# A change to a kernel

A Trainium2 kernel in Tile. Each change is traced through the code before it is run; then its result is given, and at the end why.

## The inputs

From the reference program:

~~~python
D_MODEL = 2048
BATCH = 1
SEQ = 256
DEPTH = 2
N_MIXERS = 3
HEAD_DIM = 64
ROPE_DIM = HEAD_DIM // 4
ROPE_THETA = 500000.0
NORM_EPS = 1e-5
A_HEADS = D_MODEL // HEAD_DIM
A_KV_HEADS = A_HEADS // 8
A_GROUP = A_HEADS // A_KV_HEADS
A_WIDTH = A_HEADS * HEAD_DIM
A_KV_WIDTH = A_KV_HEADS * HEAD_DIM
A_IN = 2 * A_WIDTH + 2 * A_KV_WIDTH
A_WINDOW = 128
A_QBLOCK = 128
B_HEADS = D_MODEL // HEAD_DIM
B_KV_GROUPS = 4
B_GROUP = B_HEADS // B_KV_GROUPS
B_WIDTH = B_HEADS * HEAD_DIM
B_KV_WIDTH = B_KV_GROUPS * HEAD_DIM
B_N_BRANCH = 3
B_IN = 2 * B_WIDTH + 6 * B_KV_WIDTH + B_N_BRANCH * B_HEADS
CMP_BLOCK = 32
CMP_STRIDE = 16
CMP_HIDDEN = 4 * HEAD_DIM
SLC_BLOCK = 64
SLC_TOPK = 16
B_WINDOW = 512
B_QBLOCK = 64
WIN_QBLOCK = 128
C_WIDTH = D_MODEL
C_IN = 4 * C_WIDTH
CONV_WIDTH = 3
N_A = (DEPTH + 2) // N_MIXERS
N_B = (DEPTH + 1) // N_MIXERS
N_C = DEPTH // N_MIXERS
kernel_name = "hybrid_swa_nsa_shortconv_trunk"
~~~

The reference program's inputs, by name, type and shape:

~~~text
x: float32 [1, 256, 2048]
positions: int32 [1, 256]
norm_w: float32 [2, 2048]
final_norm_w: float32 [2048]
a_w_in: float32 [1, 2048, 4608]
a_sinks: float32 [1, 32]
a_w_out: float32 [1, 2048, 2048]
b_w_in: float32 [1, 2048, 5728]
b_cmp_k_pos: float32 [1, 32, 64]
b_cmp_k_w1: float32 [1, 2048, 256]
b_cmp_k_w2: float32 [1, 256, 64]
b_cmp_v_pos: float32 [1, 32, 64]
b_cmp_v_w1: float32 [1, 2048, 256]
b_cmp_v_w2: float32 [1, 256, 64]
b_w_out: float32 [1, 2048, 2048]
c_w_in: float32 [0, 2048, 8192]
c_conv_w: float32 [0, 3, 2048]
c_w_out: float32 [0, 2048, 2048]
~~~

## The kernel

This version passes the check below. Parts that the changes do not touch are left out, as marked.

~~~python
import math
from collections import deque
from contextlib import ExitStack
import numpy as np
import concourse.bass as bass
import concourse.tile as tile
from concourse import mybir
from concourse._compat import with_exitstack
F32 = mybir.dt.float32
F32R = mybir.dt.float32r
I32 = mybir.dt.int32
AF = mybir.ActivationFunctionType
OP = mybir.AluOpType
AX = mybir.AxisListType
P = 128
D = 2048
KT = D // P
NT = 2
S = NT * P
NG = 4
HPG = 8
HD = 64
NB = 512
EPS = 1e-5
NEG = -3.0e38
FLOOR = -1.0e38
NC_CMP = 15
CH = 256
KEYS_B = 2 * S + 16
INV_FREQ = [1.0, 0.1939227432012558, 0.03760603070259094, 0.007292664609849453,
            0.0014142135623842478, 0.00027424818836152554, 5.3182957344688475e-05,
            1.0313385246263351e-05]
MAGIC = 12582912.0
TWO_PI = (6.28125, 0.0019350051879882812, 3.019916050561733e-07)
@with_exitstack
def trunk(ctx: ExitStack, tc: tile.TileContext, x, positions, norm_w, final_norm_w,
          a_w_in, a_sinks, a_w_out, b_w_in, kc_pos, kc_w1, kc_w2, vc_pos, vc_w1, vc_w2,
          b_w_out, consts, out):
    nc = tc.nc
    PE, ACT, DVE, POOL, SP = nc.tensor, nc.scalar, nc.vector, nc.gpsimd, nc.sync
    sb = ctx.enter_context(tc.tile_pool(name="sb", bufs=1))
    pp = ctx.enter_context(tc.tile_pool(name="pp", bufs=1, space=bass.MemoryType.PSUM))
    def acc_bank(name):
        return pp.tile([P, NB], F32, tag="acc", name=name, bufs=3)
    def s_bank(name):
        return pp.tile([P, NB], F32, tag="s", name=name, bufs=2)
    def t_bank(name, dt=F32):
        return pp.tile([P, 4, P], dt, tag="t", name=name, bufs=2)
    def dram(ap, off, pattern):
        return bass.AP(tensor=ap.tensor, offset=ap.offset + off, ap=pattern)
    def copy(out, in_, scale=1.0):
        ACT.activation(out, in_, AF.Copy, scale=scale)
    pos_i = sb.tile([P, NT], I32, name="pos_i")
    POOL.dma_start(pos_i, dram(positions, 0, [[1, P], [P, NT]]))
    cst = sb.tile([P, P + 8], F32, name="cst")
    SP.dma_start(cst, dram(consts, 0, [[CW, P], [1, P + 8]]))
    ident = cst[:, 0:P]
    xt = [sb.tile([P, D], F32, name=f"x{t}") for t in range(NT)]
    for h in range(2):
        for t in range(NT):
            SP.dma_start(xt[t][:, h * 1024:(h + 1) * 1024],
                         dram(x, t * P * D + h * 1024, [[D, P], [1, 1024]]))
        if h == 0:
            nw = sb.tile([32, 512], F32, tag="q32", name="nw", bufs=2)[:, 0:P]
            SP.dma_start(nw, dram(norm_w, 0, [[P, 32], [1, P]]))
    sinks = sb.tile([P, 32], F32, name="sinks")
    POOL.dma_start(sinks, dram(a_sinks, 0, [[0, P], [1, 32]]))
    identr = sb.tile([P, P], F32R, name="identr")
    DVE.tensor_copy(identr, ident)
    nhalf = sb.tile([P, 1], F32, name="nhalf")
    DVE.memset(nhalf, -0.5)
    posf = sb.tile([P, NT], F32, name="posf")
    DVE.tensor_copy(posf, pos_i)
    ang = sb.tile([P, NT, 8], F32, name="ang")
    for t in range(NT):
        DVE.tensor_scalar(ang[:, t], cst[:, P:P + 8], posf[:, t:t + 1], None, op0=OP.mult)
    red = sb.tile([P, 2, NT, 8], F32, name="red")
    rnd = sb.tile([P, 2, NT, 8], F32, name="rnd")
    for i, shift in enumerate((0.0, 0.25)):
        DVE.tensor_scalar(rnd[:, i], ang, 1.0 / (2.0 * math.pi), shift, op0=OP.mult, op1=OP.add)
        DVE.tensor_scalar(rnd[:, i], rnd[:, i], MAGIC, None, op0=OP.add)
        DVE.tensor_scalar(rnd[:, i], rnd[:, i], -MAGIC, None, op0=OP.add)
        src = ang
        for c in TWO_PI:
            DVE.scalar_tensor_tensor(red[:, i], rnd[:, i], -c, src, op0=OP.mult, op1=OP.add)
            src = red[:, i]
        if i:
            DVE.tensor_scalar(red[:, i], red[:, i], math.pi / 2, None, op0=OP.add)
    lim = float(np.nextafter(np.float32(math.pi), np.float32(0)))
    DVE.tensor_scalar(red, red, lim, -lim, op0=OP.min, op1=OP.max)
    cs = sb.tile([P, NT, 2, 8], F32, name="cs")
    sn = sb.tile([P, NT, 2, 8], F32, name="sn")
# ... lines 93 to 96 left out
    mask = sb.tile([P, 4, P], F32, name="mask")
    mask_c = sb.tile([P, NT, 16], F32, name="mask_c")
    for m in (mask, mask_c):
        POOL.memset(m, 0.0)
    for m in (mask[:, 0], mask[:, 2]):
        POOL.affine_select(out=m, in_=m, pattern=[[-1, P]], compare_op=OP.is_ge, fill=NEG,
                           base=0, channel_multiplier=1)
    POOL.affine_select(out=mask[:, 3], in_=mask[:, 3], pattern=[[1, P]], compare_op=OP.is_ge,
                       fill=NEG, base=-1, channel_multiplier=-1)
    for t in range(NT):
        POOL.affine_select(out=mask_c[:, t], in_=mask_c[:, t], pattern=[[-16, 16]],
                           compare_op=OP.is_ge, fill=NEG, base=P * t - 31, channel_multiplier=1)
    mflat = mask.rearrange("p a b -> p (a b)")
    nsink = sb.tile([P, 32], F32, name="nsink")
    DVE.tensor_scalar(nsink, sinks, -1.0, None, op0=OP.mult)
    gT = sb.tile([P, 32], F32, name="gT")
    tb = t_bank("nwT")
    PE.transpose(tb[:, 0, 0:32], nw, ident[0:32, 0:32])
    copy(gT, tb[:, 0, 0:32])
    urgent, queue = deque(), deque()
    state = {"credit": 0.0, "rate": 0.0}
    flags = set()
    def run_one():
        if urgent:
# ... lines 121 to 132 left out
    def background():
        state["credit"] = min(state["credit"] + state["rate"], 2 * state["rate"] + 200)
        while state["credit"] > 0:
            c = run_one()
            if c is None:
                state["credit"] = min(state["credit"], 0.0)
                return
            state["credit"] -= c
    def need(flag):
        while flag not in flags:
            c = run_one()
            assert c is not None, flag
    def new_hT():
        return (sb.tile([P, KT, S], F32R, tag="hT_hi", name="hT_hi"),
                sb.tile([P, KT, S], F32R, tag="hT_lo", name="hT_lo"))
    ssq = [sb.tile([P, NT, 4], F32, name=f"ssq{i}") for i in range(3)]
    rms = [sb.tile([P, NT], F32, name=f"r{i}") for i in range(3)]
    rq = [sb.tile([P, NT], F32, name=f"rq{i}") for i in range(2)]
    rh = [sb.tile([P, NT], F32, name=f"rh{i}") for i in range(2)]
    rbc = sb.tile([P, S], F32, name="rbc")
    def square(i, t, j):
        junk = sb.tile([P, NB], F32, tag="q32", name="junk", bufs=2)
        ACT.activation(junk, xt[t][:, j * NB:(j + 1) * NB], AF.Square, accum_out=ssq[i][:, t, j:j + 1])
    def rstd(i):
        ms = sb.tile([P, NT], F32, tag="ms", name="ms", bufs=2)
        DVE.tensor_reduce(ms, ssq[i], AX.X, OP.add)
        DVE.tensor_scalar(ms, ms, 1.0 / D, EPS, op0=OP.mult, op1=OP.add)
        POOL.tensor_tensor(out=rms[i], in0=ms, in1=nhalf.to_broadcast([P, NT]), op=OP.pow)
    def scales(i):
        rstd(i)
        DVE.tensor_scalar(rq[i], rms[i], HD ** -0.5, None, op0=OP.mult)
        DVE.tensor_scalar(rh[i], rms[i], 0.5, None, op0=OP.mult)
    def scale_rows(i):
        tb = t_bank("rbc")
        for t in range(NT):
            PE.transpose(tb[:, t, :], rh[i][:, t:t + 1].to_broadcast([P, P]), ident)
        copy(rbc, tb[:, 0:2, :].rearrange("p a b -> p (a b)"))
    def hT_col(i, hT, t, j):
        tb = t_bank("xT")
        for k in range(4):
            kt = 4 * j + k
            PE.transpose(tb[:, k, :], xt[t][:, kt * P:(kt + 1) * P], ident)
        for k in range(4):
            kt = 4 * j + k
            g = gT[:, i * KT + kt:i * KT + kt + 1]
            hi = hT[0][:, kt, t * P:(t + 1) * P]
            copy(hi, tb[:, k, :], scale=g)
            DVE.scalar_tensor_tensor(hT[1][:, kt, t * P:(t + 1) * P], tb[:, k, :], g, hi.bitcast(F32),
                                     op0=OP.mult, op1=OP.subtract)
    steps = []
    class Step:
        pass
    def load(st):
        raw = sb.tile([P, 1024], F32, tag="raw", name="raw", bufs=4)
        st.raw = raw
        st.dma(raw)
    def split(st):
        n = st.cols
        st.hi = sb.tile([P, 1024], F32R, tag="w_hi", name="w_hi", bufs=3)
        st.lo = sb.tile([P, 1024], F32R, tag="w_lo", name="w_lo", bufs=3)
        copy(st.hi[:, 0:n], st.raw[:, 0:n])
        DVE.tensor_sub(st.lo[:, 0:n], st.raw[:, 0:n], st.hi[:, 0:n])
    def w_dma(w, row0, nk, col0, ncol, width):
        def dma(raw):
            SP.dma_start(raw[:, 0:nk * ncol].rearrange("p (k n) -> p k n", k=nk),
                         dram(w, row0 * width + col0, [[width, P], [P * width, nk], [1, ncol]]))
        return dma
    def add_steps(w, width, col0, kind, act, post, before=None):
        blk = {}
        def mk(i):
            st = Step()
            st.cols = 1024
            st.dma = w_dma(w, i * 2 * P, 2, col0, NB, width)
            def half(b):
                if before:
                    before(i)
                hT = act()
                if i == 0:
                    blk[b] = acc_bank(f"acc{b}")
                ps = blk[b]
                for kk in range(2):
                    kt = 2 * i + kk
                    wh, wl = (w_[:, kk * NB:(kk + 1) * NB] for w_ in (st.hi, st.lo))
                    for pi, (ai, w_) in enumerate(((0, wh), (0, wl), (1, wh))):
                        first = kt == 0 and pi == 0
                        last = kt == KT - 1 and pi == 2
                        if kind == "tok":
                            PE.matmul(ps, hT[ai][:, kt, b * P:(b + 1) * P], w_, start=first, stop=last)
                        else:
                            for f in range(2):
                                fc = (2 * b + f) * P
                                PE.matmul(ps[:, f * S:(f + 1) * S], w_[:, fc:fc + P], hT[ai][:, kt, :],
                                          start=first and f == 0, stop=last, skip_group_check=True)
                if i == KT // 2 - 1:
                    post(b, ps)
            st.halves = [lambda: half(0), lambda: half(1)]
            return st
        for i in range(KT // 2):
            steps.append(mk(i))
    def rope(v, t, nh):
        tmp = sb.tile([P, 2, HPG, 16], F32, tag="rope", name="rope")
        a, b = tmp[:, 0, 0:nh, :], tmp[:, 1, 0:nh, :]
        def bc(tab, lo, n):
            return tab[:, t].rearrange("p a b -> p (a b)")[:, None, lo:lo + n].to_broadcast([P, nh, n])
        POOL.tensor_tensor(out=a, in0=v[:, :, 0:16], in1=bc(cs, 0, 16), op=OP.mult)
        POOL.tensor_tensor(out=b[:, :, 0:8], in0=v[:, :, 8:16], in1=bc(sn, 0, 8), op=OP.mult)
        POOL.tensor_tensor(out=b[:, :, 8:16], in0=v[:, :, 0:8], in1=bc(sn, 8, 8), op=OP.mult)
        POOL.tensor_tensor(out=v[:, :, 0:16], in0=a, in1=b, op=OP.add)
    qs = {}
    def post_q(layer, g):
        def post(t, ps):
            q32 = sb.tile([P, HPG, HD], F32, tag="q32", name="q32", bufs=2)
            copy(q32.rearrange("p h d -> p (h d)"), ps, scale=rq[layer][:, t:t + 1])
            rope(q32, t, HPG)
            s = sb.tile([P, HPG, 2, HD], F32R, tag="qs", name="qs", bufs=2)
            copy(s[:, :, 0, :], q32)
            DVE.tensor_sub(s[:, :, 1, :], q32, s[:, :, 0, :])
            qs[layer, g, t] = s
            flags.add(("q", layer, g, t))
        return post
    def q_transposed(layer, g, t):
        s = qs.pop((layer, g, t))
        qT = sb.tile([P, HPG, P], F32R, tag="qT", name="qT", bufs=2)
        for h in range(2):
            tb = t_bank("qT", F32R)
            for i in range(4):
                PE.transpose(tb[:, i, :], s[:, 4 * h + i].rearrange("p a d -> p (a d)"), identr)
            copy(qT[:, 4 * h:4 * h + 4, :], tb.bitcast(F32))
            yield 230.0
        return qT
    def key_stack(k32, n, name):
        s = sb.tile([P, 2, NG, 2, HD], F32R, tag="qs", name=name, bufs=2)
        src = k32[0:n, :, None, :].to_broadcast([n, NG, 2, HD])
        copy(s[0:n, 0], src)
        DVE.tensor_sub(s[0:n, 1], src, s[0:n, 0])
        return s
    def keys_to(kT, s, off):
        for hl in range(2):
            tb = t_bank("kT", F32R)
            for g in range(NG):
                PE.transpose(tb[:, g, :], s[:, hl, g].rearrange("p a d -> p (a d)"), identr)
            copy(kT[:, :, hl, off:off + P], tb.bitcast(F32))
            yield 230.0
    def post_kv(layer, kT, offs, vt):
        def post(t, ps):
            k32 = sb.tile([P, HPG, HD], F32, tag="q32", name="k32", bufs=2)[:, 0:NG]
            copy(k32.rearrange("p h d -> p (h d)"), ps[:, 0:256], scale=rms[layer][:, t:t + 1])
            DVE.tensor_scalar(vt()[:, t, :], ps[:, 256:512], rms[layer][:, t:t + 1], None, op0=OP.mult)
            rope(k32, t, NG)
            s = key_stack(k32, P, "kstack")
            urgent.append(keys_to(kT(), s, offs[t]))
        return post
    us = {}
    def post_z(layer, g):
        def post(b, ps):
            if b == 0:
                us[layer, g] = sb.tile([P, 4, S], F32, tag="u", name="u", bufs=2)
            u = us[layer, g][:, 2 * b:2 * b + 2, :]
            DVE.tensor_tensor(u, ps.rearrange("p (a b) -> p a b", a=2),
                              rbc[:, None, :].to_broadcast([P, 2, S]), op=OP.mult)
            th = sb.tile([P, 2, S], F32, tag="q32", name="th", bufs=2)
            ACT.activation(th, u, AF.Tanh)
            DVE.scalar_tensor_tensor(u, th, 1.0, u, op0=OP.add, op1=OP.mult)
            if b == 1:
                flags.add(("z", layer, g))
        return post
    def new_aT():
        return (sb.tile([P, KT, S], F32R, tag="aT_hi", name="aT_hi"),
                sb.tile([P, KT, S], F32R, tag="aT_lo", name="aT_lo"))
    def finalize(layer, g, t, pv, aT):
        while ("z", layer, g) not in flags:
            yield None
        u = us[layer, g][:, :, t * P:(t + 1) * P]
        DVE.tensor_tensor(u, u, pv, op=OP.mult)
        hi = aT[0][:, 4 * g:4 * g + 4, t * P:(t + 1) * P]
        copy(hi, u)
        DVE.tensor_sub(aT[1][:, 4 * g:4 * g + 4, t * P:(t + 1) * P], u, hi)
        flags.add(("a", layer, g, t))
        yield 0.0
    def evac(i, out, in_):
        if i % 2:
            DVE.tensor_copy(out, in_)
        else:
            copy(out, in_)
    def pt_tile():
        return sb.tile([P, 4, P], F32, tag="pt", name="pt", bufs=4)
    def pv_pair(pv, v, pts, first, last):
        for par in range(2):
            PE.matmul(pv[par * HD:(par + 1) * HD], v, pts[par], start=first, stop=last)
    def a_scores(g, t, kT, qT, par, sm, nm, den):
# ... lines 323 to 340 left out
        es = sb.tile([P, 4], F32, tag="es", name="es", bufs=2)
# ... lines 342 to 344 left out
        DVE.tensor_tensor(den, den, es, op=OP.add)
        DVE.reciprocal(den, den)
        POOL.tensor_tensor(out=sm[0][:, :, 0:n], in0=sm[0][:, :, 0:n],
                           in1=den[:, :, None].to_broadcast([P, 4, n]), op=OP.mult)
        yield 0.0
    def p_transposed(sms, br, off, k):
        pts = []
        for par in range(2):
            tb = t_bank("pT")
            for i in range(4):
                PE.transpose(tb[:, i, :], sms[par][br][:, i, off:off + P], ident)
            pt = pt_tile()
            evac(par + k, pt, tb)
            pts.append(pt)
            yield 440.0
        return pts
    def sm_tile():
        return sb.tile([P, 4, S], F32, tag="sm", name="sm", bufs=4)
    def pv_blocks(sms, blocks, pv, close):
        prev = None
        for k, (br, off, v) in enumerate(blocks):
            pts = yield from p_transposed(sms, br, off, k)
            if prev:
                pv_pair(pv, *prev, prev_first, False)
                yield 900.0
            prev, prev_first = (v, pts), k == 0
        pv_pair(pv, *prev, prev_first, close)
        yield 900.0
    def zip_pieces(a, b):
        live = [x_ for x_ in (a, b) if x_ is not None]
        while live:
            for x_ in list(live):
                try:
                    yield next(x_)
                except StopIteration:
                    live.remove(x_)
    def pv_bank():
        return pp.tile([P, 4, P], F32, tag="pv", name="pv", bufs=1)
    def a_front(g, t, kT, box):
        while ("q", 0, g, t) not in flags:
            yield None
        qT = yield from q_transposed(0, g, t)
        sms = []
        for par in range(2):
            sm = [sm_tile()]
            nm = sb.tile([P, 4], F32, tag="nm", name="nm", bufs=4)
            den = sb.tile([P, 4], F32, tag="den", name="den", bufs=4)
            yield from a_scores(g, t, kT, qT, par, sm, nm, den)
            sms.append(sm)
        box.append(sms)
    def a_back(g, t, vt, sms, aT):
        pv = pv_bank()
        gs = slice(g * HD, (g + 1) * HD)
        yield from pv_blocks(sms, [(0, i * P, vt[:, t - i, gs]) for i in range(t + 1)], pv, True)
        yield from finalize(0, g, t, pv, aT)
    def pipeline(units, front, back):
        prev = None
        for u in units + [None]:
            box = []
            fr = front(*u, box) if u else None
            bk = back(*prev[0], prev[1]) if prev else None
            yield from zip_pieces(fr, bk)
            prev = (u, box[0]) if u else None
    A_IN = a_w_in.shape[2]
    hT0 = new_hT()
    kTA = sb.tile([P, NG, 2, KEYS_B], F32R, tag="kT", name="kTA")
    vA = sb.tile([P, NT, NG * HD], F32, tag="va", name="vA")
    aTA = new_aT()
    def first_block(i):
        if i not in first_done:
            first_done.add(i)
            j = i // 2 + 1
            if j < 4:
                hT_col(0, hT0, i % 2, j)
            for t, jj in {0: [(0, 0), (0, 1)], 1: [(1, 0), (1, 1)], 2: [(0, 2), (0, 3)], 3: [(1, 2), (1, 3)]}.get(i, []):
                square(0, t, jj)
            if i == 4:
                scales(0)
            if i == 5:
                scale_rows(0)
    first_done = set()
    add_steps(a_w_in[0], A_IN, 2048, "tok", lambda: hT0,
              post_kv(0, lambda: kTA, (P, 0), lambda: vA), before=first_block)
    for g in range(NG):
        add_steps(a_w_in[0], A_IN, g * NB, "tok", lambda: hT0, post_q(0, g))
        add_steps(a_w_in[0], A_IN, 2560 + g * NB, "feat", lambda: hT0, post_z(0, g))
    nA = len(steps)
    hT1 = []
    def out_before(layer):
        def before(i):
            for t in range(NT):
                need(("a", layer, i // 2, t))
        return before
    def hT_gen(j):
        for t in range(NT):
            hT_col(1, hT1[0], t, j)
            yield 440.0
        flags.add(("hT", j))
        if j == 3:
            scales(1)
            yield 0.0
            scale_rows(1)
            yield 220.0
    def post_out_a(j):
        def post(t, ps):
            cols = slice(j * NB, (j + 1) * NB)
            DVE.tensor_tensor(xt[t][:, cols], ps, xt[t][:, cols], op=OP.add)
            square(1, t, j)
            if t == NT - 1:
                if not hT1:
                    hT1.append(new_hT())
                urgent.append(hT_gen(j))
        return post
    for j in range(4):
        add_steps(a_w_out[0], D, j * NB, "tok", lambda: aTA, post_out_a(j),
                  before=out_before(0) if j == 0 else None)
    nA_out = len(steps)
    B_IN = b_w_in.shape[2]
    hT_b = lambda: hT1[0]
    lay = {}
    def b_tiles():
        lay["kT"] = sb.tile([P, NG, 2, KEYS_B], F32R, tag="kT", name="kTB")
        lay["vs"] = sb.tile([P, NT, NG * HD], F32, tag="va", name="vs")
        lay["vw"] = sb.tile([P, NT, NG * HD], F32, tag="vw", name="vw")
        lay["kc"] = [room(NG * P).rearrange("p (g u) -> p g u", g=NG) for _ in range(2)]
        lay["vbd"] = sb.tile([P, NG, P], F32R, tag="vbd", name="vbd")
        lay["gate"] = sb.tile([P, NT, 3, 32], F32, tag="gate", name="gate")
        DVE.memset(lay["kT"][:, :, :, 271:272].bitcast(F32), 0.0)
        DVE.memset(lay["vbd"].bitcast(F32), 0.0)
    def kc_gen(t, s):
        for kind in range(2):
            tb = t_bank("kcT")
            for g in range(NG):
                PE.transpose(tb[:, g, :], s[:, kind * NG + g].rearrange("p a d -> p (a d)"), ident)
            for par in range(2):
                rows = slice(par * HD, (par + 1) * HD)
                evac(par, lay["kc"][kind][rows, :, t * HD:(t + 1) * HD], tb[rows, :, par::2])
            yield 440.0
        if t == NT - 1:
            for kind in range(2):
                yield from mlp_inputs(kind)
    def post_kc(t, ps):
        if t == 0:
            b_tiles()
        s = sb.tile([P, 2 * NG, 2, HD], F32, tag="qs", name="kcdup", bufs=2)
        DVE.tensor_scalar(s, ps.rearrange("p (a d) -> p a d", d=HD)[:, :, None, :].to_broadcast([P, 2 * NG, 2, HD]),
                          rms[1][:, t:t + 1], None, op0=OP.mult)
        urgent.append(kc_gen(t, s))
    mlp = {}
    POS = {0: kc_pos, 1: vc_pos}
    W1 = {0: kc_w1, 1: vc_w1}
    W2 = {0: kc_w2, 1: vc_w2}
    def room(n, rows=P):
        o = mlp["used"]
        mlp["used"] += n
        return mlp["room"][0:rows, o:o + n]
    def mlp_loads():
        mlp["X"] = sb.tile([P, KT * S], F32R, tag="aT_hi", name="X")
        mlp["room"] = sb.tile([P, KT * S], F32, tag="aT_lo", name="room")
        mlp["used"] = 0
        for kind in range(2):
            mlp["pos", kind] = room(P, KT)
            POOL.dma_start(mlp["pos", kind], dram(POS[kind], 0, [[P, KT], [1, P]]))
            mlp["w2", kind] = room(2 * HD).rearrange("p (a d) -> p a d", a=2)
            POOL.dma_start(mlp["w2", kind], dram(W2[kind], 0, [[HD, P], [P * HD, 2], [1, HD]]))
        mlp["fold"] = room(60, 122)
        POOL.dma_start(mlp["fold"], dram(consts, P + 8, [[CW, 122], [1, 60]]))
        mlp["sel"] = room(NG * HD, 60).rearrange("p (a d) -> p a d", a=NG)
        POOL.dma_start(mlp["sel"], dram(consts, P + 68, [[CW, 60], [HD, NG], [1, HD]]))
    def mlp_inputs(kind):
        tb = t_bank("posT")
        PE.transpose(tb[:, 0, 0:KT], mlp["pos", kind], ident[0:KT, 0:KT])
        X = mlp["X"][:, kind * 2048:kind * 2048 + KT * 122].rearrange("p (k m) -> p k m", k=KT)
        posT = tb[:, 0, 0:KT]
        copy(X[:, :, 60], posT)
        DVE.tensor_sub(X[:, :, 121], posT, X[:, :, 60])
        kcT = lay["kc"][kind]
        for g in range(NG):
            base = kcT[:, g, :]
            src = bass.AP(tensor=base.tensor, offset=base.offset, ap=[base.ap[0], [1, KT], [8, NC_CMP]])
            hi = X[:, :, g * NC_CMP:(g + 1) * NC_CMP]
            copy(hi, src)
            DVE.tensor_sub(X[:, :, 61 + g * NC_CMP:61 + (g + 1) * NC_CMP], src, hi)
            if g % 2:
                yield 60.0
        mlp["X", kind] = X
        flags.add(("X", kind))
        yield 0.0
    def mlp_tail(kind, ps):
        H = room(CH)
        copy(H[0:122], ps[0:122, 0:CH])
        yield 0.0
        tb = t_bank("hid")
        for ut in range(2):
            PE.matmul(tb[:, ut, 0:60], H[0:122, ut * P:(ut + 1) * P], mlp["fold"], start=True, stop=True)
        xg, x3 = (room(120).rearrange("p (a b) -> p a b", a=2) for _ in range(2))
        copy(xg, tb[:, 0:2, 0:60])
        DVE.tensor_tensor(x3, xg, xg, op=OP.mult)
        DVE.tensor_scalar(x3, x3, 0.044715, 1.0, op0=OP.mult, op1=OP.add)
        DVE.tensor_tensor(x3, x3, xg, op=OP.mult)
        ACT.activation(x3, x3, AF.Tanh, scale=math.sqrt(2.0 / math.pi))
        DVE.tensor_scalar(xg, xg, 0.5, None, op0=OP.mult)
        DVE.scalar_tensor_tensor(xg, x3, 1.0, xg, op0=OP.add, op1=OP.mult)
        yield 220.0
        yield 0.0
        tb = t_bank("cmp")
        for ut in range(2):
            PE.matmul(tb[0:60, 0, 0:HD], xg[:, ut, :], mlp["w2", kind][:, ut, :], start=ut == 0, stop=ut == 1)
        c32 = room(HD, 60)
        copy(c32, tb[0:60, 0, 0:HD])
        yield 220.0
        if kind == 0:
            s = sb.tile([P, 1024], F32R, tag="qs", name="cstack", bufs=2)[0:60, 0:256].rearrange(
                "p (a b d) -> p a b d", a=2, b=2)
            src = c32[:, None, :].to_broadcast([60, 2, HD])
            copy(s[:, 0], src)
            DVE.tensor_sub(s[:, 1], src, s[:, 0])
            yield 0.0
            tb = t_bank("ckT", F32R)
            for hl in range(2):
                PE.transpose(tb[:, hl, 0:60], s[:, hl].rearrange("p a d -> p (a d)"), identr[0:60, 0:60])
            for hl in range(2):
                copy(lay["kT"][:, :, hl, 256:271],
                     tb[:, hl, 0:60].bitcast(F32).rearrange("p (g c) -> p g c", g=NG))
            yield 110.0
            flags.add("kcmp")
        else:
            yield 0.0
            tb = t_bank("vsel")
            for g in range(NG):
                for b in range(2):
                    PE.matmul(tb[b * HD:(b + 1) * HD, g, 0:HD], mlp["sel"][:, g, :], c32, start=True, stop=True)
            vh = sb.tile([P, 1024], F32R, tag="qs", name="vh", bufs=2)[:, 0:256].rearrange("p (g d) -> p g d", g=NG)
            copy(vh, tb[:, :, 0:HD])
            for b in range(2):
                for hl in range(2):
                    rows = slice(b * HD + hl * 32, b * HD + hl * 32 + 32)
                    o = lay["vbd"][rows, :, b * HD:(b + 1) * HD]
                    if hl == 0:
                        copy(o, vh[rows].bitcast(F32))
                    else:
                        DVE.tensor_sub(o, tb[rows, :, 0:HD], vh[rows])
            yield 900.0
            flags.add("vcmp")
    def add_mlp(kind):
        box = {}
        def mk(i):
            st = Step()
            st.cols = 1024
            st.dma = w_dma(W1[kind][0], i * 4 * P, 4, 0, CH, CH)
            def half(b):
                if i == 0 and b == 0:
                    need(("X", kind))
                    box["ps"] = acc_bank("mlp")
                X = mlp["X", kind]
                ps = box["ps"]
                for kk in (2 * b, 2 * b + 1):
                    kt = 4 * i + kk
                    for pi, w_ in enumerate((st.hi, st.lo)):
                        PE.matmul(ps[0:122, 0:CH], X[:, kt, :], w_[:, kk * CH:(kk + 1) * CH],
                                  start=kt == 0 and pi == 0, stop=kt == KT - 1 and pi == 1)
                if i == 3 and b == 1:
                    urgent.append(mlp_tail(kind, ps))
            st.halves = [lambda: half(0), lambda: half(1)]
            return st
        for i in range(4):
            steps.append(mk(i))
    def gate_gen(g32):
        tb = t_bank("gate")
        for t in range(NT):
            PE.transpose(tb[:, t, 0:96], g32[:, t * P:(t + 1) * P], ident[0:96, 0:96])
        for t in range(NT):
            o = lay["gate"][:, t].rearrange("p a b -> p (a b)")
            ACT.activation(o, tb[:, t, 0:96], AF.Tanh, scale=rh[1][:, t:t + 1])
        DVE.tensor_scalar(lay["gate"], lay["gate"], 0.5, 0.5, op0=OP.mult, op1=OP.add)
        flags.add("gate")
        yield 220.0
    def add_gates():
        box = {}
# ... lines 624 to 627 left out
            def half(b):
                if i == 0 and b == 0:
                    box["ps"] = acc_bank("gates")
                ps, hT = box["ps"], hT_b()
                for kk in range(4 * b, 4 * b + 4):
                    kt = 8 * i + kk
                    wh, wl = (w_[:, kk * 96:(kk + 1) * 96] for w_ in (st.hi, st.lo))
                    for pi, (ai, w_) in enumerate(((0, wh), (0, wl), (1, wh))):
                        PE.matmul(ps[0:96, 0:S], w_, hT[ai][:, kt, :], start=kt == 0 and pi == 0,
                                  stop=kt == KT - 1 and pi == 2)
                if i == 1 and b == 1:
                    g32 = room(S, 96)
                    copy(g32, ps[0:96, 0:S])
                    urgent.append(gate_gen(g32))
# ... lines 642 to 645 left out
    def b_before(i):
        if i % 2 == 0:
            need(("hT", i // 2))
    def b_add(col, kind, post, before=None):
        add_steps(b_w_in[0], B_IN, col, kind, hT_b, post, before=before)
    aTB = []
# ... lines 652 to 699 left out
    def cmp_softmax(g, t, sc):
        mx = sb.tile([P, HPG], F32, tag="mx", name="mx")
        DVE.tensor_reduce(mx, sc, AX.X, OP.max)
        DVE.tensor_scalar(mx, mx, FLOOR, None, op0=OP.max)
# ... lines 704 to 709 left out
        POOL.tensor_tensor(out=sc, in0=sc, in1=mx[:, :, None].to_broadcast([P, HPG, 16]), op=OP.mult)
        pc = sb.tile([P, HPG, 2, 2, 16], F32R, tag="pc", name="pc")
        src = sc[:, :, None, :].to_broadcast([P, HPG, 2, 16])
# ... lines 713 to 715 left out
    def b_front(g, t, box):
        while ("q", 1, g, t) not in flags or "kcmp" not in flags or "gate" not in flags:
            yield None
        qT = yield from q_transposed(1, g, t)
        sms = []
        sc = sb.tile([P, HPG, 16], F32, tag="sc", name="sc", bufs=2)
        for par in range(2):
            sm = [sm_tile() for _ in range(2)]
            nm = sb.tile([P, 2, 4], F32, tag="nmb", name="nmb", bufs=4)
            den = sb.tile([P, 2, 4], F32, tag="denb", name="denb", bufs=4)
            yield from b_scores(g, t, qT, par, sm, nm, den, sc)
            sms.append(sm)
        pc = cmp_softmax(g, t, sc)
        yield 0.0
        box.append((sms, pc))
    def b_back(g, t, ctx_):
        sms, pc = ctx_
        if not aTB:
            aTB.append(new_aT())
        while "vcmp" not in flags:
            yield None
        gs = slice(g * HD, (g + 1) * HD)
        vs, vw = lay["vs"], lay["vw"]
        if t == 0:
            blocks = [(0, 0, vs[:, 0, gs]), (1, 0, vw[:, 0, gs])]
        else:
            blocks = [(0, 0, vs[:, 1, gs]), (0, P, vs[:, 0, gs]), (1, 0, vw[:, 0, gs]), (1, P, vw[:, 1, gs])]
        pv = pv_bank()
        yield from pv_blocks(sms, blocks, pv, False)
        tb = t_bank("pcT", F32R)
        for i in range(4):
            PE.transpose(tb[:, i, :], pc[:, 2 * i:2 * i + 2].rearrange("p a b c d -> p (a b c d)"), identr)
        pcT = sb.tile([P, 4, P], F32R, tag="pt", name="pcT", bufs=4)
        copy(pcT, tb.bitcast(F32))
        yield 230.0
        yield 0.0
        PE.matmul(pv.rearrange("p a b -> p (a b)"), lay["vbd"][:, g, :], pcT.rearrange("p a b -> p (a b)"),
                  start=False, stop=True)
        yield 220.0
        yield from finalize(1, g, t, pv, aTB[0])
    gf = {}
    def post_out_b(j):
        def post(t, ps):
            cols = slice(j * NB, (j + 1) * NB)
            if not gf:
                gf["t"] = sb.tile([P, KT * S], F32, tag="hT_hi", name="gf")[:, 0:D]
                POOL.dma_start(gf["t"], dram(final_norm_w, 0, [[0, P], [1, D]]))
            DVE.tensor_tensor(xt[t][:, cols], ps, xt[t][:, cols], op=OP.add)
            square(2, t, j)
            POOL.tensor_tensor(out=xt[t][:, cols], in0=xt[t][:, cols], in1=gf["t"][:, cols], op=OP.mult)
        return post
    for j in range(4):
        add_steps(b_w_out[0], D, j * NB, "tok", lambda: aTB[0], post_out_b(j),
                  before=out_before(1) if j == 0 else None)
    units = [(g, t) for g in range(NG) for t in range(NT)]
    queue.append(pipeline(units, lambda g, t, box: a_front(g, t, kTA, box),
                          lambda g, t, sms: a_back(g, t, vA, sms, aTA)))
    n = len(steps)
    AHEAD, LOADS = 2, 4
    for i, st in enumerate(steps):
        st.idx = i
    for i in range(min(LOADS, n)):
        load(steps[i])
    for t in range(NT):
        hT_col(0, hT0, t, 0)
    for i in range(AHEAD):
        split(steps[i])
    rates = [(0, 450.0), (nA, 900.0), (nA + 8, 600.0), (nA_out, 700.0), (nB, 1200.0)]
    for i, st in enumerate(steps):
        for start, r in rates:
            if i == start:
                state["rate"] = r
        if i == nA_out:
            mlp_loads()
        if i == nA + 8:
            queue.append(pipeline(units, b_front, b_back))
        if i + LOADS < n:
            load(steps[i + LOADS])
        if i + AHEAD < n:
            split(steps[i + AHEAD])
        for h in st.halves:
            h()
            background()
    rstd(2)
    for h in range(2):
        for t in range(NT):
            v = xt[t][:, h * 1024:(h + 1) * 1024]
            if t == 0:
                DVE.tensor_scalar(v, v, rms[2][:, t:t + 1], None, op0=OP.mult)
            else:
                copy(v, v, scale=rms[2][:, t:t + 1])
            SP.dma_start(dram(out, t * P * D + h * 1024, [[D, P], [1, 1024]]), v)
CW = P + 8 + 60 + NG * HD
def _consts():
    c = np.zeros((P, CW), np.float32)
    c[:, 0:P] = np.eye(P, dtype=np.float32)
    c[:, P:P + 8] = np.asarray(INV_FREQ, np.float32)
    fold = c[:, P + 8:P + 68]
    for m in range(60):
        fold[m, m] = 1.0
        fold[61 + m, m] = 1.0
    fold[60, :] = 1.0
    fold[121, :] = 1.0
    sel = c[:, P + 68:].reshape(P, NG, 4, 16)
    for g in range(NG):
        for j in range(NC_CMP):
            sel[g * NC_CMP + j, g, :, j] = 1.0
    return c
_INS = ["x", "positions", "norm_w", "final_norm_w", "a_w_in", "a_sinks", "a_w_out", "b_w_in",
        "b_cmp_k_pos", "b_cmp_k_w1", "b_cmp_k_w2", "b_cmp_v_pos", "b_cmp_v_w1", "b_cmp_v_w2", "b_w_out"]
def kernel(**inputs):
    import concourse.bacc as _bacc
    from concourse.bass_utils import run_bass_kernel_spmd as _run
    nc = _bacc.Bacc("TRN2", target_bir_lowering=False, num_devices=1)
    arrays, args = {}, []
    data = {name: np.ascontiguousarray(inputs[name]) for name in _INS}
    data["consts"] = _consts()
    for name, a in data.items():
        arrays[f"in_{name}"] = a
        args.append(nc.dram_tensor(f"in_{name}", a.shape, mybir.dt.from_np(a.dtype), kind="ExternalInput").ap())
    args.append(nc.dram_tensor("out_0", (1, S, D), F32, kind="ExternalOutput").ap())
    with tile.TileContext(nc) as tc:
        trunk(tc, *args)
    r = _run(nc, [arrays], core_ids=[0])
    return r.results[0]["out_0"]
~~~

## The check

Each version is built for the chip and then run in the instruction-level simulator with its race detector on. The run must end, and the outputs must be finite and agree with the reference within bounds. A version can fail by a data race, a semaphore race, a deadlock, NaN or inf, wrong values, a read of memory that it has not written, or a refusal by the build. The simulator fills memory that was never written with NaN and refuses most reads of bytes that still belong to an earlier tile. Tile gives a tile its slot at its first write; tiles of one tag take their slots in the order in which the code first writes them, while other ready work may be reordered; a deadlock over slots is found when the kernel is built. The race detector takes semaphore waits and drains, with what follows from them, as order. Queue order serves between TensorE's matmuls and transposes, except in the row-tile case below; on another engine it does not order a compute instruction's write after an earlier compute instruction's read, whatever the distance. It also counts as data races, when nothing orders them, two engines on one PSUM bank and 32-partition quadrant, reads included; two matmuls from different row tiles of one tiling mode into one bank and quadrant; and two Pool instructions in which different Q7 cores both read or both write the same 16 partitions, the cores being counted from each operand's start partition. A wait on an engine's compute instruction covers its earlier compute instructions. Most reads of SBUF or PSUM bytes last written under another tensor's name are refused, padding included.

## Change 1, to the kernel above

~~~diff
--- before.py
+++ after.py
@@ -1,3 +1,4 @@
+import heapq
 import math
 from collections import deque
 from contextlib import ExitStack
@@ -23,6 +24,7 @@
 NB = 512
 EPS = 1e-5
 NEG = -3.0e38
+FIRST, LAST = 1 << 20, -(1 << 20)
 FLOOR = -1.0e38
 NC_CMP = 15
 CH = 256
@@ -32,14 +34,241 @@
             1.0313385246263351e-05]
 MAGIC = 12582912.0
 TWO_PI = (6.28125, 0.0019350051879882812, 3.019916050561733e-07)
+def _sliced_shape(shape, idx):
+    idx = idx if isinstance(idx, tuple) else (idx,)
+    out, box, d = [], [], 0
+    for i in idx:
+        if i is None:
+            out.append(1)
+            continue
+        n = shape[d]
+        d += 1
+        if isinstance(i, slice):
+            r = range(*i.indices(n))
+            out.append(len(r))
+            box.append((r[0], r[-1] + 1))
+        else:
+            box.append((i, i + 1))
+    return tuple(out) + tuple(shape[d:]), tuple(box)
+def _rearranged_shape(shape, pattern, kw):
+    def parse(side):
+        groups, cur = [], None
+        for tok in side.replace("(", " ( ").replace(")", " ) ").split():
+            if tok == "(":
+                cur = []
+            elif tok == ")":
+                groups.append(cur)
+                cur = None
+            elif cur is None:
+                groups.append([tok])
+            else:
+                cur.append(tok)
+        return groups
+    lhs, rhs = (parse(s) for s in pattern.split("->"))
+    size = dict(kw)
+    for group, n in zip(lhs, shape):
+        free = [a for a in group if a not in size]
+        known = math.prod(size[a] for a in group if a in size)
+        for a in free:
+            size[a] = n // known
+    return tuple(math.prod(size[a] for a in g) for g in rhs)
+class View:
+    def __init__(self, base, steps, shape, dtype, box):
+        self.base, self.steps, self.shape, self.dtype, self.box = base, steps, tuple(shape), dtype, box
+    def _with(self, step, shape=None, dtype=None, box=None):
+        return View(self.base, self.steps + (step,), shape or self.shape, dtype or self.dtype, box or self.box)
+    def __getitem__(self, idx):
+        shape, box = _sliced_shape(self.shape, idx)
+        return self._with(lambda a: a[idx], shape, box=None if self.steps else box)
+    def rearrange(self, pattern, **kw):
+        return self._with(lambda a: a.rearrange(pattern, **kw), _rearranged_shape(self.shape, pattern, kw))
+    def bitcast(self, dt):
+        return self._with(lambda a: a.bitcast(dt), dtype=dt)
+    def to_broadcast(self, shape):
+        return self._with(lambda a: a.to_broadcast(shape), shape)
+    def strides(self, ap):
+        return self._with(lambda a: bass.AP(tensor=a.tensor, offset=a.offset, ap=[a.ap[0]] + ap),
+                          (self.shape[0],) + tuple(n for _, n in ap))
+    def resolve(self):
+        a = self.base.real()
+        for step in self.steps:
+            a = step(a)
+        return a
+class Tile(View):
+    def __init__(self, plan, pool, shape, dtype, tag, name, bufs, psum):
+        super().__init__(self, (), shape, dtype, None)
+        self.pool, self.tag, self.name, self.bufs, self.psum = pool, tag, name, bufs, psum
+        self.accesses, self.tile, self.left, self.made = [], None, 0, False
+        ring = plan.rings.setdefault((id(pool), tag), [])
+        self.before = ring[-1] if ring else None
+        self.old = ring[-bufs] if len(ring) >= bufs else None
+        ring.append(self)
+    def real(self):
+        if not self.made:
+            if self.before is not None:
+                self.before.real()
+            self.made = True
+            self.tile = self.pool.tile(list(self.shape), self.dtype, tag=self.tag, name=self.name, bufs=self.bufs)
+        return self.tile
+class Ring:
+    def __init__(self, plan, pool, psum=False):
+        self.plan, self.pool, self.psum = plan, pool, psum
+    def tile(self, shape, dtype, name, tag=None, bufs=1):
+        return Tile(self.plan, self.pool, shape, dtype, tag or name, name, bufs, self.psum)
+class Engine:
+    def __init__(self, plan, name, real):
+        self.plan, self.name, self.real = plan, name, real
+    def __getattr__(self, method):
+        return lambda *args, **kw: self.plan.record(self, method, args, kw)
+class Op:
+    pass
+def _overlap(a, b):
+    return a is None or b is None or all(x[0] < y[1] and y[0] < x[1] for x, y in zip(a, b))
+def _price(eng, method, args, kw, out, ins):
+    n = math.prod(out.shape[1:]) if out is not None else 0
+    if eng == "PE":
+        lhs = args[1] if len(args) > 1 else kw["lhsT"]
+        r = lhs.dtype == F32R
+        if method == "transpose":
+            return (out.shape[-1] * (1 if r else 2) / 2.4 + 2, 0)
+        if r:
+            return (max(n, 256) / 2.4 + 2, 0)
+        return (n * (4 if out.shape[0] > 64 else 2) / 2.4 + 2, 0)
+    if method == "dma_start":
+        return (1050 if eng == "POOL" else 60, 2200)
+    ptrs = sum(isinstance(kw.get(k), View) for k in ("scale", "bias", "scalar", "scalar1"))
+    ptrs += sum(isinstance(a, View) and math.prod(a.shape[1:]) == 1 and n > 2 for a in args[1:])
+    psum = any(v.base.psum for v in ins)
+    if eng == "ACT":
+        return (0.833 * n + (51 if psum else 93) + 93 * ptrs + (93 if "accum_out" in kw else 0), 0)
+    if eng == "DVE":
+        fast = method in ("tensor_copy", "tensor_scalar") and not psum
+        m = max(n, *(math.prod(v.shape[1:]) for v in ins)) if ins else n / 2
+        return ((0.52 if fast else 1.042) * m + 69 + 61 * ptrs + 10, 0)
+    return (1.667 * n + 185 + (300 if kw.get("op") == OP.pow else 0), 0)
+class Plan:
+    LATENCY = {"PE": 220, "ACT": 150, "DVE": 150, "POOL": 150, "SP": 0}
+    SLACK = {"PE": 400, "ACT": 0, "DVE": 0, "POOL": 0, "SP": 0}
+    BYTES_NS = 350.0
+    def __init__(self):
+        self.rings, self.ops, self.early = {}, [], 0
+    def record(self, eng, method, args, kw):
+        operands = list(enumerate(args)) + list(kw.items())
+        outs = [a for n, a in operands if isinstance(a, View) and n in (0, "out", "accum_out")]
+        ins = [a for n, a in operands if isinstance(a, View) and n not in (0, "out", "accum_out")]
+        op = Op()
+        op.i, op.eng, op.early = len(self.ops), eng.name, self.early
+        op.deps, op.order = set(), set()
+        def emit():
+            def real(a):
+                return a.resolve() if isinstance(a, View) else a
+            return getattr(eng.real, method)(*[real(a) for a in args], **{k: real(a) for k, a in kw.items()})
+        op.emit = emit
+        for vs, writes in ((ins, False), (outs, True)):
+            for v in vs:
+                b = v.base
+                if not b.accesses:
+                    if b.old is not None:
+                        op.deps.update(a[0] for a in b.old.accesses)
+                    if b.before is not None and b.before.accesses:
+                        op.order.add(b.before.accesses[0][0])
+                for j, box, wrote, who in b.accesses:
+                    if ((writes or wrote) and _overlap(v.box, box)) or (b.psum and who != eng.name):
+                        op.deps.add(j)
+        for vs, writes in ((ins, False), (outs, True)):
+            for v in vs:
+                v.base.accesses.append((op.i, v.box, writes, eng.name))
+        op.bases = {id(v.base): v.base for v in ins + outs}.values()
+        for b in op.bases:
+            b.left += 1
+        op.deps.discard(op.i)
+        op.order.discard(op.i)
+        big = [v for v in outs if v is not kw.get("accum_out")]
+        op.cost, op.tail = _price(eng.name, method, args, kw, big[0] if big else None, ins)
+        op.bytes = 0
+        if method == "dma_start":
+            v = (outs + ins)[0]
+            op.bytes = 4 * math.prod(v.shape)
+        self.ops.append(op)
+        return op
+    def order(self):
+        ops = self.ops
+        users = [[] for _ in ops]
+        left = [0] * len(ops)
+        ready = [0.0] * len(ops)
+        for op in ops:
+            left[op.i] = len(op.deps) + len(op.order)
+            for d in op.deps:
+                users[d].append((op.i, True))
+            for d in op.order:
+                users[d].append((op.i, False))
+        free = dict.fromkeys(self.LATENCY, 0.0)
+        waiting = {e: [] for e in free}
+        able = {e: [] for e in free}
+        events, dma_free = [0.0], 0.0
+        for op in ops:
+            if not left[op.i]:
+                heapq.heappush(waiting[op.eng], (0.0, op.i))
+        started = []
+        for i in (39,40,46,47,58): print(i, ops[i].eng, sorted(ops[i].deps), ops[i].order, [(b.tag,b.name,b.before and b.before.name,b.old and b.old.name,b.accesses[:2]) for b in ops[i].bases])
+        while events:
+            t = heapq.heappop(events)
+            moved = True
+            while moved:
+                moved = False
+                for e in free:
+                    if free[e] > t:
+                        continue
+                    while waiting[e] and waiting[e][0][0] <= t:
+                        i = heapq.heappop(waiting[e])[1]
+                        heapq.heappush(able[e], (i - ops[i].early, i))
+                    if not able[e]:
+                        if waiting[e]:
+                            heapq.heappush(events, waiting[e][0][0])
+                        continue
+                    i = heapq.heappop(able[e])[1]
+                    op = ops[i]
+                    op.start = t
+                    end = t + op.cost
+                    free[e] = end
+                    if op.bytes:
+                        dma_free = max(dma_free, end + 700) + op.bytes / self.BYTES_NS
+                        end = dma_free + 1500
+                    heapq.heappush(events, free[e])
+                    started.append((t, i))
+                    moved = True
+                    for u, data in users[i]:
+                        o = ops[u]
+                        at = t
+                        if data:
+                            at = end + (0 if o.eng == op.eng and not op.bytes
+                                        else self.LATENCY[op.eng] + self.SLACK[o.eng])
+                        ready[u] = max(ready[u], at)
+                        left[u] -= 1
+                        if not left[u]:
+                            heapq.heappush(waiting[o.eng], (ready[u], u))
+                            heapq.heappush(events, max(t, ready[u]))
+        assert len(started) == len(ops)
+        self.length = max(op.start + op.cost for op in ops)
+        return [ops[i] for _, i in started]
+    def emit(self):
+        for op in self.order():
+            op.emit()
+            for b in op.bases:
+                b.left -= 1
+                if not b.left:
+                    b.tile = None
 @with_exitstack
 def trunk(ctx: ExitStack, tc: tile.TileContext, x, positions, norm_w, final_norm_w,
           a_w_in, a_sinks, a_w_out, b_w_in, kc_pos, kc_w1, kc_w2, vc_pos, vc_w1, vc_w2,
           b_w_out, consts, out):
     nc = tc.nc
-    PE, ACT, DVE, POOL, SP = nc.tensor, nc.scalar, nc.vector, nc.gpsimd, nc.sync
-    sb = ctx.enter_context(tc.tile_pool(name="sb", bufs=1))
-    pp = ctx.enter_context(tc.tile_pool(name="pp", bufs=1, space=bass.MemoryType.PSUM))
+    plan = Plan()
+    PE, ACT, DVE, POOL, SP = (Engine(plan, n, e) for n, e in (
+        ("PE", nc.tensor), ("ACT", nc.scalar), ("DVE", nc.vector), ("POOL", nc.gpsimd), ("SP", nc.sync)))
+    sb = Ring(plan, ctx.enter_context(tc.tile_pool(name="sb", bufs=1)))
+    pp = Ring(plan, ctx.enter_context(tc.tile_pool(name="pp", bufs=1, space=bass.MemoryType.PSUM)), psum=True)
+    ctx.enter_context(tc.manual_schedule())
     def acc_bank(name):
         return pp.tile([P, NB], F32, tag="acc", name=name, bufs=3)
     def s_bank(name):
@@ -188,10 +417,12 @@
         st.dma(raw)
     def split(st):
         n = st.cols
+        plan.early = FIRST
         st.hi = sb.tile([P, 1024], F32R, tag="w_hi", name="w_hi", bufs=3)
         st.lo = sb.tile([P, 1024], F32R, tag="w_lo", name="w_lo", bufs=3)
         copy(st.hi[:, 0:n], st.raw[:, 0:n])
         DVE.tensor_sub(st.lo[:, 0:n], st.raw[:, 0:n], st.hi[:, 0:n])
+        plan.early = 0
     def w_dma(w, row0, nk, col0, ncol, width):
         def dma(raw):
             SP.dma_start(raw[:, 0:nk * ncol].rearrange("p (k n) -> p k n", k=nk),
@@ -217,12 +448,16 @@
                         first = kt == 0 and pi == 0
                         last = kt == KT - 1 and pi == 2
                         if kind == "tok":
+                            plan.early = LAST
                             PE.matmul(ps, hT[ai][:, kt, b * P:(b + 1) * P], w_, start=first, stop=last)
+                            plan.early = 0
                         else:
+                            plan.early = LAST
                             for f in range(2):
                                 fc = (2 * b + f) * P
                                 PE.matmul(ps[:, f * S:(f + 1) * S], w_[:, fc:fc + P], hT[ai][:, kt, :],
                                           start=first and f == 0, stop=last, skip_group_check=True)
+                            plan.early = 0
                 if i == KT // 2 - 1:
                     post(b, ps)
             st.halves = [lambda: half(0), lambda: half(1)]
@@ -520,8 +755,7 @@
         DVE.tensor_sub(X[:, :, 121], posT, X[:, :, 60])
         kcT = lay["kc"][kind]
         for g in range(NG):
-            base = kcT[:, g, :]
-            src = bass.AP(tensor=base.tensor, offset=base.offset, ap=[base.ap[0], [1, KT], [8, NC_CMP]])
+            src = kcT[:, g, :].strides([[1, KT], [8, NC_CMP]])
             hi = X[:, :, g * NC_CMP:(g + 1) * NC_CMP]
             copy(hi, src)
             DVE.tensor_sub(X[:, :, 61 + g * NC_CMP:61 + (g + 1) * NC_CMP], src, hi)
@@ -805,6 +1039,7 @@
             else:
                 copy(v, v, scale=rms[2][:, t:t + 1])
             SP.dma_start(dram(out, t * P * D + h * 1024, [[D, P], [1, 1024]]), v)
+    plan.emit()
 CW = P + 8 + 60 + NG * HD
 def _consts():
     c = np.zeros((P, CW), np.float32)
~~~

### Trace

1. Hunks in order.
   - Import `heapq`; constants `FIRST`, `LAST`.
   - New classes: `View` and `Tile` (lazy tiles), `Ring`, `Engine` (records calls), `_price`, and `Plan` (dependencies, a timing simulation, `emit`). `order()` also has a `print` over five op numbers.
   - `trunk`: engines and pools become recorders, and `tc.manual_schedule()` is entered. Every SBUF and PSUM tag is affected.
   - `split`: `plan.early = FIRST` around the w_hi/w_lo work.
   - `half`: `plan.early = LAST` around the main matmuls into tag `acc`.
   - `mlp_inputs`: the hand-built AP becomes `.strides(...)`.
   - End of `trunk`: `plan.emit()`.

2. `.strides([[1, KT], [8, NC_CMP]])` on `kcT[:, g, :]`: does it leave the row? The highest offset is 15 + 8·14 = 127, inside the 128 columns of one g. The base is a slice of `room`, whose box survives the `rearrange`, so the overlap test still sees the right columns. The operand is the one built before.

3. Does `View` compute shapes and boxes safely? `_sliced_shape` skips `None` and takes `r[0], r[-1] + 1` for stepped slices such as `par::2`. A slice taken after an earlier step keeps the first box, which is a superset. A broadcast or bitcast keeps the box. Overlap is therefore never understated. The debug `print` indexes op 58; the program records thousands of ops and `View` has no `__len__`, so the truth tests there are harmless.

4. Do dependencies cover operands? `outs` takes position 0, `out` and `accum_out`; `ins` takes the rest. A DMA to `out` has a plain AP at position 0, so `outs` is empty and the source tile is in `ins`. Two engines on one PSUM tile are tied by `(b.psum and who != eng.name)`. Within one tile, ordering across engines is covered.

5. Is slot reuse covered? The code is:
   `if not b.accesses:` / `op.deps.update(a[0] for a in b.old.accesses)` / `op.order.add(b.before.accesses[0][0])`.
   Both edges go only to the op recorded first on the tile. A second op on the tile gets an edge only through `_overlap` with an earlier access, or through another engine in PSUM. Question: does every tile's second write overlap its first? In `hT_col` the four writes are `tb[:, k, :]`, k = 0..3. Their boxes in dim 1 are (0,1), (1,2), (2,3), (3,4), which are disjoint, and all are PE. So k = 1, 2, 3 carry no edge to k = 0, to the old tile's readers, or to the previous tile's first write.

6. The first trips on tag `t` (bufs=2) test this. Its ring is `nwT`, then `xT` for t=0 (call it X0), then `xT` for t=1 (X1).
   - `nwT`: its transpose reads `nw` and `ident`; the reader is `copy(gT, ...)`.
   - X0: `old` is None, `before` is nwT. Only k=0 gets the order edge to the nwT transpose.
   - X1: `old` = nwT, `before` = X0. Only k=0 gets the edges to nwT's accesses and to X0's first write.
   - X0 and X1, k = 1..3: their only inputs are `xt[t]` and `ident`.

7. When does each become ready in `order()`? At time 0 POOL comes before SP in `free`. The POOL DMA of `pos_i` costs 1050, so `dma_free` = 1750 + 3 = 1753. Then on SP, 60 ns apart:
   - `cst`, 128·136·4 = 69632 bytes: 199 ns, `dma_free` 1952.
   - x t=0 h=0, 524288 bytes: 1498 ns, 3450.
   - x t=1 h=0: 4948.
   - `nw`, 32·128·4 = 16384 bytes: 47 ns, 4995.
   The second POOL DMA, `sinks`, starts at 1050, after these SP starts.
   A PE user is ready at `dma_free` + 1500 + 0 + 400: X0's k=1..3 at about 5350, X1's k=1..3 at about 6848, the nwT transpose at about 6895. The columns read, k·128 up to 511, lie in the h=0 half, so the box test does not make them wait for the second half.

8. What does PE start, then? At 5350, X0's k=1, 2, 3 (k=0 is held by its order edge). Each costs 128·2/2.4 + 2 = 109 ns, so PE is idle by about 5680. At 6848 X1's k=1 is the only able op and starts. At 6895 nwT becomes able and starts when PE frees, at about 6957. The emission therefore begins X0 k=1, k=2, k=3, X1 k=1, and only then nwT. The lower number of nwT cannot help, since it was not ready at 6848.

9. Is an early write harmless in Tile? `real()` makes the tiles in ring order, but the slot is taken at the first write. X0 takes one of the two `t` slots and X1 the other. nwT, emitted next, needs a slot freed by X0 or X1.
   - X0 is free only when its readers are done: `copy(hi, tb[:, k, :], scale=g)`, with g from `gT`.
   - `gT` is written by `copy(gT, tb[:, 0, 0:32])`, which reads nwT.
   - X1's readers need `gT` too.
   So nwT waits for X0 or X1, and both wait for nwT. If slots instead went by creation order, X1 would need nwT's slot while its write stands ahead of nwT's in the PE order; that is a cycle as well. `tc.manual_schedule()` keeps the emitted order, as its name and the purpose of the plan indicate.

10. The same hole elsewhere, briefly. In `feat` blocks f=0 writes `ps[:, 0:256]` and f=1 writes `ps[:, 256:512]`, so f=1 lacks the edge to the bank's old reader and to f=0. The Trainium skill's PSUM page says that a `first_mm` matmul clears the whole bank's bits, so f=1 ahead of f=0 would lose its sum. The f=1 matmul can become ready before f=0 where f=0 waits for the old bank. This is a later fault.

11. Ring `sm` in layer B: four slots and four tiles per unit, with front and back zipped. Edges to `old` use only accesses already recorded, so reads recorded later would be missed. How often this happens depends on `b_scores`, which is left out; the forecast does not rest on it.

12. Weighing: the missing edges on second writes bite first at tag `t`, among the first PE instructions, and the order follows from fixed arithmetic in the plan. The slot cycle nwT, `gT`, X0/X1 is met when the kernel is built, before any value can be wrong. A deadlock is forecast; the `feat` fault would come only behind it.

Verdict before the run: it deadlocks (chance of passing: 5 in 100).

### Result

The version deadlocked.

~~~text
DeadlockException: Deadlock detected!
Tile xT_146 (needed by I-154, InstMatmult from kernel.py::165) is waiting for a slot of tag 't' of pool 'pp' (bufs=2); all of that tag's slots are held by xT_138, xT_147.
Tile raw_222 (needed by I-223, InstDMACopy from kernel.py::165) is waiting for a slot of tag 'raw' (without tag= or offset=, a tile's tag is its name) of pool 'sb' (bufs=4); all of that tag's slots are held by raw_79, raw_81, raw_83, raw_85.
If the tiles on a line above must be live at the same time, raise bufs= for their tag or give some of them another tag.
  line 1072, in kernel: with tile.TileContext(nc) as tc:
~~~

## Trying a fix

Step 5 found the hole, but the message names other tiles. At about 5350 the ready transposes are k=1..3 of X0 and also of the fourth tile of tag `t`, `first_block(0)`'s `hT_col(0, hT0, 0, 1)`, which reads columns below 1024 of the same half. They take both slots (xT_138, xT_147); `real()` also made xT_146, which is X1, whose k=1 (I-154) then waits. nwT, `gT` and all readers follow. raw_222 waits likely behind this stall. The line that set it off is `if not b.accesses:`, whose edges bind one op and miss reads of `old` recorded later (step 11). A repair must bind every access: the plan therefore grants slots itself, in first-access order, after all accesses of a holder. Step 10's `feat` order is kept by program order within each PSUM tile.

~~~diff
--- before.py
+++ after.py
@@ -100,4 +100,5 @@
         self.pool, self.tag, self.name, self.bufs, self.psum = pool, tag, name, bufs, psum
         self.accesses, self.tile, self.left, self.made = [], None, 0, False
+        self.key, self.turn, self.began = (id(pool), tag), None, False
         ring = plan.rings.setdefault((id(pool), tag), [])
         self.before = ring[-1] if ring else None
@@ -153,4 +154,5 @@
     def __init__(self):
         self.rings, self.ops, self.early = {}, [], 0
+        self.turns = {}
     def record(self, eng, method, args, kw):
         operands = list(enumerate(args)) + list(kw.items())
@@ -168,11 +170,9 @@
             for v in vs:
                 b = v.base
-                if not b.accesses:
-                    if b.old is not None:
-                        op.deps.update(a[0] for a in b.old.accesses)
-                    if b.before is not None and b.before.accesses:
-                        op.order.add(b.before.accesses[0][0])
+                if b.turn is None:
+                    b.turn = self.turns.get(b.key, 0)
+                    self.turns[b.key] = b.turn + 1
                 for j, box, wrote, who in b.accesses:
-                    if ((writes or wrote) and _overlap(v.box, box)) or (b.psum and who != eng.name):
+                    if ((writes or wrote) and _overlap(v.box, box)) or b.psum:
                         op.deps.add(j)
         for vs, writes in ((ins, False), (outs, True)):
@@ -211,7 +211,14 @@
                 heapq.heappush(waiting[op.eng], (0.0, op.i))
         started = []
+        slots, turn = {}, dict.fromkeys(self.turns, 0)
+        def fits(op, t):
+            return all(b.began or (b.turn == turn[b.key] and
+                                   min(slots.setdefault(b.key, [0.0] * b.bufs), default=t + 1) <= t)
+                       for b in op.bases)
         for i in (39,40,46,47,58): print(i, ops[i].eng, sorted(ops[i].deps), ops[i].order, [(b.tag,b.name,b.before and b.before.name,b.old and b.old.name,b.accesses[:2]) for b in ops[i].bases])
         while events:
             t = heapq.heappop(events)
+            while events and events[0] <= t:
+                heapq.heappop(events)
             moved = True
             while moved:
@@ -222,10 +229,11 @@
                     while waiting[e] and waiting[e][0][0] <= t:
                         i = heapq.heappop(waiting[e])[1]
-                        heapq.heappush(able[e], (i - ops[i].early, i))
-                    if not able[e]:
-                        if waiting[e]:
-                            heapq.heappush(events, waiting[e][0][0])
+                        able[e].append((i - ops[i].early, i))
+                    fit = [k for k in able[e] if fits(ops[k[1]], t)]
+                    if not fit:
                         continue
-                    i = heapq.heappop(able[e])[1]
+                    k = min(fit)
+                    able[e].remove(k)
+                    i = k[1]
                     op = ops[i]
                     op.start = t
@@ -235,4 +243,14 @@
                         dma_free = max(dma_free, end + 700) + op.bytes / self.BYTES_NS
                         end = dma_free + 1500
+                    for b in op.bases:
+                        if not b.began:
+                            b.began, b.uses, b.done = True, b.left, 0.0
+                            slots[b.key].remove(min(slots[b.key]))
+                            turn[b.key] += 1
+                        b.uses -= 1
+                        b.done = max(b.done, end + self.LATENCY[op.eng])
+                        if not b.uses:
+                            slots[b.key].append(b.done)
+                            heapq.heappush(events, b.done)
                     heapq.heappush(events, free[e])
                     started.append((t, i))
~~~

No op is emitted before its tile holds one of `bufs` slots, and a slot returns only after every access of its holder has been emitted, so the emitted order alone cannot run out of slots. Whole-tile order in PSUM closes the `feat` fault. Remaining risks are a missing dependency in `record`, the left-out lines, a stalled plan caught by `assert len(started) == len(ops)`, and how `manual_schedule()` treats releases. These weigh moderately. Chance of passing: 72 in 100.

The patched version passed the check.

The run confirms that slots granted by the plan, with program order inside each PSUM tile, end the deadlock and keep the outputs right; it was not run on a chip. It cures the fault. `or b.psum` orders more than needed: disjoint transposes and plain reads on one engine lose their freedom. No run tested the `feat` order alone. The debug `print` in `order()` still stands.

## Why change 1 failed

The rule, settled for Tile: a tile takes its slot at its first write, whichever write the emitted order puts first. A slot edge on the first recorded op therefore protects nothing when a disjoint write of the same tile can be emitted before it.

Before the change these lines were traced in program order and Tile's own scheduler gave out the slots, so `nwT` had its slot of tag `t` before any `xT` tile.

On a chip. The build stops while the instructions are being ordered, so no program exists and nothing reaches a chip.

The trace in hindsight. Step 5 decided it: later writes to a tile carry no slot edge. The traced cycle left out the tile that holds the second slot. Step 8, "X1's k=1 is the only able op" and "PE is idle by about 5680": the t=0, j=1 tile's k = 1..3 are ready at 5350 too and run to about 6002; at 6848 the t=1, j=1 tile's are able as well. The emission order that step 8 gives is therefore false too: the t=0, j=1 tile's k = 1..3 come between X0's k=3 and X1's k=1. In step 9, "X1 the other" is false: `xT_147` holds that slot, by the plan's arithmetic the t=0, j=1 tile. So "nwT waits for X0 or X1, and both wait for nwT" and step 12's "X0/X1" name a wrong holder. The message has X1 waiting first; `nwT` stands behind it in the PE order. Step 10's `feat` order was not reached in the failing version; `or b.psum` closes it in the patched version. Step 11 left open how often later reads are missed, since `b_scores` is left out; the patched version counts all accesses before it frees a slot.

To carry over. When a kernel's own planner reorders instructions over Tile slots, check that every access to a tile, not only the first one recorded, is ordered behind the slot's release, and list all tiles of the tag whose inputs are ready early, including those recorded later.
